# Rework of the opening phase: input and constant load order, scratch layout in the shared `room` tile, raw weight buffering, and timing of the first GLA head's scaling

A Trainium2 kernel in Tile, reviewed for correctness before it was run.

## The reference

~~~python
import jax, jax.numpy as jnp
from jax import lax
import numpy as np
D_MODEL = 2048
BATCH = 1
SEQ = 256
DEPTH = 1
N_META = 16
BLOCK = 128
PAD = BLOCK - N_META
EPS = 1e-6
MASK_VALUE = -1e30
FOX_HEADS = 8
FOX_HEAD_DIM = D_MODEL // 16
FOX_WIDTH = FOX_HEADS * FOX_HEAD_DIM
GLA_HEADS = 4
GLA_KEY_WIDTH = D_MODEL // 2
GLA_VAL_WIDTH = D_MODEL
GLA_DK = GLA_KEY_WIDTH // GLA_HEADS
GLA_DV = GLA_VAL_WIDTH // GLA_HEADS
GLA_RANK = 16
GLA_TAU = 16.0
GLA_CHUNK = 64
D_FF = 4 * D_MODEL
SPLITS = (FOX_WIDTH, FOX_WIDTH, FOX_WIDTH, FOX_HEADS,
          GLA_KEY_WIDTH, GLA_KEY_WIDTH, GLA_VAL_WIDTH, GLA_VAL_WIDTH, GLA_RANK,
          D_MODEL, D_MODEL)
D_IN_PROJ = 3 * FOX_WIDTH + FOX_HEADS + 2 * GLA_KEY_WIDTH + 2 * GLA_VAL_WIDTH + GLA_RANK + 2 * D_MODEL
kernel_name = "fox_gla_gated_hybrid_block"
def rmsnorm(x, g):
    xf = x.astype(jnp.float32)
    y = xf * lax.rsqrt(jnp.mean(xf * xf, axis=-1, keepdims=True) + EPS)
    return (y * g.astype(jnp.float32)).astype(x.dtype)
def split_heads(t, h):
    b, l, _ = t.shape
    return t.reshape(b, l, h, -1).transpose(0, 2, 1, 3)
def forgetting_attention(q, k, v, f_logit, b_forget):
    B, L, _ = q.shape
    Lp = L + PAD
    pad4 = ((0, 0), (0, 0), (PAD, 0), (0, 0))
    qh = jnp.pad(split_heads(q, FOX_HEADS), pad4)
    kh = jnp.pad(split_heads(k, FOX_HEADS), pad4)
    vh = jnp.pad(split_heads(v, FOX_HEADS), pad4)
    log_f = jax.nn.log_sigmoid((f_logit + b_forget).astype(jnp.float32))
    log_f = jnp.pad(log_f.transpose(0, 2, 1), ((0, 0), (0, 0), (PAD, 0)))
    c = jnp.cumsum(log_f, axis=-1)
    scale = FOX_HEAD_DIM ** -0.5
    pos = np.arange(Lp)
    outs = []
    for i in range(Lp // BLOCK):
        q0, q1 = i * BLOCK, (i + 1) * BLOCK
        s = jnp.einsum('bhqd,bhkd->bhqk', qh[:, :, q0:q1], kh[:, :, :q1],
                       preferred_element_type=jnp.float32) * scale
        s = s + c[:, :, q0:q1, None] - c[:, :, None, :q1]
        mask = (pos[None, :q1] <= pos[q0:q1, None]) & (pos[None, :q1] >= PAD)
        s = jnp.where(mask, s, MASK_VALUE)
        p = jax.nn.softmax(s, axis=-1)
        outs.append(jnp.einsum('bhqk,bhkd->bhqd', p.astype(vh.dtype), vh[:, :, :q1]))
    o = jnp.concatenate(outs, axis=2)[:, :, PAD:]
    return o.transpose(0, 2, 1, 3).reshape(B, L, FOX_WIDTH)
def gated_linear_attention(q, k, v, g):
    B, L, _ = q.shape
    Lp = L + PAD
    N, C = Lp // GLA_CHUNK, GLA_CHUNK
    def chunks(t):
        t = jnp.pad(t.astype(jnp.float32), ((0, 0), (PAD, 0), (0, 0)))
        return t.reshape(B, N, C, GLA_HEADS, -1).transpose(0, 3, 1, 2, 4)
    qc = chunks(q) * (GLA_DK ** -0.5)
    kc, vc, gc = chunks(k), chunks(v), chunks(g)
    b = jnp.cumsum(gc, axis=3)
    b_last = b[:, :, :, -1:]
    q_dec = qc * jnp.exp(b)
    k_inv = kc * jnp.exp(-b)
    k_end = kc * jnp.exp(b_last - b)
    causal = np.tril(np.ones((C, C), dtype=bool))
    a = jnp.where(causal, jnp.einsum('bhnck,bhnsk->bhncs', q_dec, k_inv), 0.0)
    o_intra = jnp.einsum('bhncs,bhnsv->bhncv', a, vc)
    def step(S, inp):
        qd, ke, vv, dl = inp
        o = jnp.einsum('bhck,bhkv->bhcv', qd, S)
        S = S * dl[..., None] + jnp.einsum('bhck,bhcv->bhkv', ke, vv)
        return S, o
    S0 = jnp.zeros((B, GLA_HEADS, GLA_DK, GLA_DV), jnp.float32)
    xs = (jnp.moveaxis(q_dec, 2, 0), jnp.moveaxis(k_end, 2, 0), jnp.moveaxis(vc, 2, 0),
          jnp.moveaxis(jnp.exp(b_last[:, :, :, 0]), 2, 0))
    _, o_inter = lax.scan(step, S0, xs)
    o = o_intra + jnp.moveaxis(o_inter, 0, 2)
    return o.transpose(0, 2, 3, 1, 4).reshape(B, Lp, GLA_VAL_WIDTH)[:, PAD:]
def head_rmsnorm(o, g):
    B, L, _ = o.shape
    oh = o.reshape(B, L, GLA_HEADS, GLA_DV)
    oh = oh * lax.rsqrt(jnp.mean(oh * oh, axis=-1, keepdims=True) + EPS)
    return oh.reshape(B, L, GLA_VAL_WIDTH) * g.astype(jnp.float32)
def hybrid_mixer(xn, w_in, b_forget, w_alpha2, b_alpha, gla_norm_g, w_o_fox, w_o_gla, w_out):
    proj = xn @ w_in
    split_points = np.cumsum(SPLITS)[:-1].tolist()
    (fq, fk, fv, ff, gq, gk, gv, gr, ga, gate_fox, gate_gla) = jnp.split(proj, split_points, axis=-1)
    o_fox = forgetting_attention(fq, fk, fv, ff, b_forget)
    g_log = jax.nn.log_sigmoid((ga @ w_alpha2 + b_alpha).astype(jnp.float32)) / GLA_TAU
    o_gla = gated_linear_attention(gq, gk, gv, g_log)
    o_gla = (head_rmsnorm(o_gla, gla_norm_g) * jax.nn.silu(gr.astype(jnp.float32))).astype(xn.dtype)
    y = jax.nn.sigmoid(gate_fox) * (o_fox @ w_o_fox) + jax.nn.sigmoid(gate_gla) * (o_gla @ w_o_gla)
    return y @ w_out
def squared_relu_mlp(xn, w1, w2):
    return jnp.square(jax.nn.relu(xn @ w1)) @ w2
def setup_inputs(seed: int = 0) -> dict:
    key = jax.random.key(seed)
    ks = jax.random.split(key, 16)
    nrm = lambda k, shape, fan_in: jax.random.normal(k, shape, jnp.float32) * (fan_in ** -0.5)
    gain = lambda k, shape: 1.0 + 0.02 * jax.random.normal(k, shape, jnp.float32)
    return {
        "x": jax.random.normal(ks[0], (BATCH, SEQ, D_MODEL), jnp.float32),
        "meta_tokens": jax.random.normal(ks[1], (N_META, D_MODEL), jnp.float32),
        "norm_mix_g": gain(ks[2], (DEPTH, D_MODEL)),
        "w_in": nrm(ks[3], (DEPTH, D_MODEL, D_IN_PROJ), D_MODEL),
        "b_forget": jax.random.uniform(ks[4], (DEPTH, FOX_HEADS), jnp.float32, 1.0, 5.0),
        "w_alpha2": nrm(ks[5], (DEPTH, GLA_RANK, GLA_KEY_WIDTH), GLA_RANK),
        "b_alpha": 0.01 * jax.random.normal(ks[6], (DEPTH, GLA_KEY_WIDTH), jnp.float32),
        "gla_norm_g": gain(ks[7], (DEPTH, GLA_VAL_WIDTH)),
        "w_o_fox": nrm(ks[8], (DEPTH, FOX_WIDTH, D_MODEL), FOX_WIDTH),
        "w_o_gla": nrm(ks[9], (DEPTH, GLA_VAL_WIDTH, D_MODEL), GLA_VAL_WIDTH),
        "w_out": nrm(ks[10], (DEPTH, D_MODEL, D_MODEL), D_MODEL),
        "norm_mlp_g": gain(ks[11], (DEPTH, D_MODEL)),
        "w_ff1": nrm(ks[12], (DEPTH, D_MODEL, D_FF), D_MODEL),
        "w_ff2": nrm(ks[13], (DEPTH, D_FF, D_MODEL), D_FF),
        "final_norm_g": gain(ks[14], (D_MODEL,)),
    }
def reference(x, meta_tokens, norm_mix_g, w_in, b_forget, w_alpha2, b_alpha, gla_norm_g,
              w_o_fox, w_o_gla, w_out, norm_mlp_g, w_ff1, w_ff2, final_norm_g):
    B = x.shape[0]
    meta = jnp.broadcast_to(meta_tokens[None].astype(x.dtype), (B, N_META, D_MODEL))
    h = jnp.concatenate([meta, x], axis=1)
    for l in range(DEPTH):
        h = h + hybrid_mixer(rmsnorm(h, norm_mix_g[l]), w_in[l], b_forget[l], w_alpha2[l],
                             b_alpha[l], gla_norm_g[l], w_o_fox[l], w_o_gla[l], w_out[l])
        h = h + squared_relu_mlp(rmsnorm(h, norm_mlp_g[l]), w_ff1[l], w_ff2[l])
    return rmsnorm(h, final_norm_g)[:, N_META:]
_drawn_inputs = setup_inputs
def setup_inputs(seed=0):
    import zlib
    import numpy as np
    out = dict(_drawn_inputs(seed))
    spreads = {}
    factors = {'norm_mix_g': 3.667,
     'b_alpha': 8.0,
     'gla_norm_g': 8.0,
     'norm_mlp_g': 11.643,
     'final_norm_g': 7.759}
    for name, (base, spread) in spreads.items():
        noise = np.random.default_rng([zlib.crc32(name.encode()), seed]).standard_normal(out[name].shape)
        drawn = base * np.exp(spread * noise) if base else spread * noise
        out[name] = __import__('jax').numpy.asarray(drawn.astype(out[name].dtype))
    for name, factor in factors.items():
        out[name] = (out[name] * factor).astype(out[name].dtype)
    return out
~~~

## The kernel before

This version passed the check below.

~~~python
from contextlib import ExitStack
import concourse.bass as bass
import concourse.tile as tile
from concourse import mybir
from concourse._compat import with_exitstack
F32 = mybir.dt.float32
F32R = mybir.dt.float32r
BF16 = mybir.dt.bfloat16
I32 = mybir.dt.int32
AF = mybir.ActivationFunctionType
ALU = mybir.AluOpType
AX = mybir.AxisListType
PSUM = bass.MemoryType.PSUM
P = 128
D = 2048
KT = D // P
NM = 16
NT = 256
NA = NM + NT
EPS = 1e-6
FOX_H, FOX_D = 8, 128
GLA_H, GLA_DK, GLA_DV = 4, 256, 512
C = 64
R = (NM + C - 1, NM + 3 * C - 1, 2 * P - 1)
G1, G2 = P - NM, 2 * P - NM
Q = NT + (NT - G1) + NM
STACK = ((0, 0), (64, 1), (96, 0))
D_FF = 8192
NG = 4
MASKED = -1e30
BIG = 3.0e38
RAW = 4
NL = 4
O_FQ, O_FK, O_FV, O_FF = 0, 1024, 2048, 3072
O_GQ, O_GK, O_GV, O_GR = 3080, 4104, 5128, 7176
O_GA, O_GF, O_GG = 9224, 9240, 11288
def stream():
    s = []
    for h in range(GLA_H):
        gates = [("in", O_GR + 512 * h + 128 * i, 0) for i in range(4)]
        keys = [("in", O_GK + 256 * h + 128 * i, 0) for i in range(2)]
        queries = [("in", O_GQ + 256 * h + 128 * i, 0) for i in range(2)]
        s += gates + queries + keys if h == 0 else keys + queries
        s += [("in", O_GV + 512 * h + 128 * i, 0) for i in range(4)]
        if h > 0:
            s += gates
    for h in range(FOX_H):
        s += [("in", o + 128 * h, 0) for o in (O_FK, O_FQ, O_FV)]
    for j in range(0, KT, 2):
        s += [("in", O_GF + 128 * j, 0), ("in", O_GG + 128 * j, 0)]
        s += [("in", O_GF + 128 * (j + 1), 0), ("in", O_GG + 128 * (j + 1), 0)]
        s += [("fox", 128 * j, 0)]
        s += [("gla", 128 * j, 0), ("gla", 128 * (j + 1), 0)]
    s += [("out", 128 * j, 0) for j in range(KT)]
    for g in range(NG):
        s += [("ff1", 2048 * g + 128 * j, 0) for j in range(KT)]
        s += [("ff2", 128 * j, 2048 * g) for j in range(KT)]
    return s
@with_exitstack
def trunk(ctx: ExitStack, tc: tile.TileContext, hT, w_small, w_all, consts, w_alpha2, out):
    nc = tc.nc
    serial = [0]
    def nm(s):
        serial[0] += 1
        return f"{s}_{serial[0]}"
    const = ctx.enter_context(tc.tile_pool(name="const", bufs=1))
    keep = ctx.enter_context(tc.tile_pool(name="keep", bufs=1))
    wp = ctx.enter_context(tc.tile_pool(name="wp", bufs=5))
    tmp = ctx.enter_context(tc.tile_pool(name="tmp", bufs=2))
    dram = ctx.enter_context(tc.tile_pool(name="dram", bufs=1, space=bass.MemoryType.DRAM))
    pg = ctx.enter_context(tc.tile_pool(name="pg", bufs=3, space=PSUM))
    px = ctx.enter_context(tc.tile_pool(name="px", bufs=5, space=PSUM))
    cum = ExitStack()
    lin = cum.enter_context(tc.tile_pool(name="lin", bufs=1))
    def bank(pool, s):
        return pool.tile([P, 512], F32, tag="bank", name=nm(s))
    waiting = []
    def later(n, fn):
        waiting.append([n, fn])
    def issued():
        for e in list(waiting):
            e[0] -= 1
            if e[0] <= 0:
                waiting.remove(e)
                e[1]()
    def flush():
        while waiting:
            issued()
    chunk = [0]
    HK = KT // 2
    def pair():
        return wp.tile([P, HK, 2, P], F32R, tag="wt", name=nm("wt"))
    def weight_half(c, i, hi=None):
        raw = wp.tile([P, HK * P], F32, tag="raw", name=nm("raw"), bufs=RAW)
        both = pair()
        lo = both[:, :, 1, :]
        if hi is None:
            hi = both[:, :, 0, :]
        def step(k0, n):
            k = slice(k0, k0 + n)
            cols = slice(k0 * P, (k0 + n) * P)
            nc.sync.dma_start(raw[:, cols], w_all[c][:, i * HK * P + cols.start : i * HK * P + cols.stop])
            r = raw.rearrange("p (k m) -> p k m", m=P)[:, k, :]
            nc.scalar.copy(hi[:, k, :], r)
            nc.vector.tensor_tensor(lo[:, k, :], r, hi[:, k, :].bitcast(F32), op=ALU.subtract)
        return hi, lo, step
    def next_weights(keep_hi=None):
        c = chunk[0]
        chunk[0] += 1
        parts = []
        for i in range(2):
            hi, lo, step = weight_half(c, i, None if keep_hi is None else keep_hi[:, HK * i : HK * (i + 1), :])
            step(0, HK)
            parts.append((hi, lo))
        return lambda k: (parts[k // HK][0][:, k % HK, :], parts[k // HK][1][:, k % HK, :])
    def mac2(ps, hi, lo, x, first, last):
        nc.tensor.matmul(ps, hi, x, start=first, stop=False)
        nc.tensor.matmul(ps[:, 0:NT], lo, x[:, 0, :], start=False, stop=last)
    def gemm2(w, x, k0=0, nk=KT):
        ps = bank(pg, "ps")
        for k in range(nk):
            hi, lo = w(k0 + k)
            mac2(ps, hi, lo, x[k], k == 0, k == nk - 1)
        issued()
        return ps
    def gemm_all(w, x, n=NA):
        ps = bank(pg, "psa")
        for k in range(KT):
            hi, lo = w(k)
            nc.tensor.matmul(ps[:, 0:n], hi, x[:, k, 0, :], start=(k == 0), stop=False)
            nc.tensor.matmul(ps[:, 0:n], lo, x[:, k, 0, :], start=False, stop=False)
            nc.tensor.matmul(ps[:, 0:n], hi, x[:, k, 1, :], start=False, stop=(k == KT - 1))
        issued()
        return ps
    def total(ps, t=None):
        b = tmp.tile([P, NT], F32, tag="evb", name=nm("evb"))
        nc.scalar.copy(b, ps[:, NT:512])
        if t is None:
            t = tmp.tile([P, NT], F32, tag="evt", name=nm("evt"), bufs=4)
        nc.vector.tensor_tensor(t, ps[:, 0:NT], b, op=ALU.add)
        return t
    def split_to(dst_hi, dst_lo, src):
        nc.scalar.copy(dst_hi, src)
        nc.vector.tensor_tensor(dst_lo, src, dst_hi.bitcast(F32), op=ALU.subtract)
    def split(pool, tag, src, bufs=None):
        kw = {} if bufs is None else {"bufs": bufs}
        hi = pool.tile(list(src.shape), F32R, tag=tag + "h", name=nm(tag + "h"), **kw)
        lo = pool.tile(list(src.shape), F32R, tag=tag + "l", name=nm(tag + "l"), **kw)
        split_to(hi, lo, src)
        return hi, lo
    def three(out, lhs, rhs, first, last):
        nc.tensor.matmul(out, lhs[0], rhs[0], start=first, stop=False)
        nc.tensor.matmul(out, lhs[0], rhs[1], start=False, stop=False)
        nc.tensor.matmul(out, lhs[1], rhs[0], start=False, stop=last)
    ones = const.tile([P, NA], F32, name="ones")
    nc.vector.memset(ones, 1.0)
    def root(sums, n, scale):
        v = tmp.tile([P, 3], F32, tag="rv", name=nm("rv"))[:, 0:n]
        nc.vector.tensor_scalar(v, sums, scale, EPS, op0=ALU.mult, op1=ALU.add)
        y = tmp.tile([P, 3], F32, tag="ry", name=nm("ry"))[:, 0:n]
        i = tmp.tile([P, 3], I32, tag="ri", name=nm("ri"))[:, 0:n]
        nc.vector.tensor_scalar(i, v.bitcast(I32), 1, None, op0=ALU.logical_shift_right)
        nc.vector.tensor_scalar(y.bitcast(I32), i, -1.0, 1597463007.0, op0=ALU.mult, op1=ALU.add)
        r = tmp.tile([P, 3], F32, tag="rr", name=nm("rr"))[:, 0:n]
        for _ in range(3):
            nc.vector.tensor_tensor(r, y, y, op=ALU.mult)
            nc.vector.scalar_tensor_tensor(r, r, -0.5, v, op0=ALU.mult, op1=ALU.mult)
            nc.vector.scalar_tensor_tensor(y, r, 1.5, y, op0=ALU.add, op1=ALU.mult)
        return y
    def token_sums(ps, parts, tiles):
        for c, t in enumerate(tiles):
            for i, p in enumerate(parts):
                nc.tensor.matmul(ps[:, c : c + 1], p[:, t : t + P], ones[:, 0:1], start=(i == 0),
                                 stop=(i == len(parts) - 1))
    def spread(ps, y, tiles, n):
        d = tmp.tile([P, NA], F32, tag="diag", name=nm("diag"), bufs=1)[:, 0:n]
        done = 0
        for c, t in enumerate(tiles):
            nc.vector.tensor_scalar(d[:, done : t + P], ident[:, done - t :], y[:, c : c + 1], None,
                                    op0=ALU.mult)
            done = t + P
        nc.tensor.matmul(ps[:, 0:n], ones[:, 0:P], d, start=True, stop=True)
    def operand(pool, name, size, places, tag):
        t = pool.tile([P, size], F32R, tag=tag, name=nm(name))
        rows = []
        for at, gap in places:
            both = t[:, at : at + 2 * gap].rearrange("p (o t) -> p o t", t=gap) if at + 2 * gap <= size else None
            rows.append(both[:, :, 0:NT])
        return rows
    S1, S2 = 10264, 8244
    AT_S1 = [(40 + 512 * k, NT) for k in range(KT)]
    AT_S2 = [(16 + 512 * k, NT) for k in range(KT)]
    h = keep.tile([P, KT, NA + 3], F32, name="h")
    x = keep.tile([P, S1], F32R, tag="s1", name="x")
    x = x[:, 24 : 24 + 640 * KT].rearrange("p (k o t) -> p k o t", o=2, t=320)[:, :, :, 0:NA]
    xt = [x[:, k, :, NM:NA] for k in range(KT)]
    cons = const.tile([P, 425], F32, name="cons")
    ident, scan = cons[:, 0:P], cons[:, P : P + NA]
    ggn, ba, bf = cons[:, 400:416], cons[:, 416:424], cons[:, 424:425]
    room = keep.tile([P, KT * 2 * NT], F32, tag="s2", name="room")
    at_room = [0]
    def take(*shape):
        n = 1
        for d in shape:
            n *= d
        ap = room[:, at_room[0] : at_room[0] + n]
        at_room[0] += n
        if len(shape) == 2:
            ap = ap.rearrange("p (a b) -> p a b", b=shape[1])
        return ap
    wsm = take(KT, 40)
    wa2 = take(1024)
    nc.gpsimd.memset(wa2, 0.0)
    def gain(i, k):
        return h[:, k, NA + i : NA + i + 1]
    NF = 7
    warm = bank(px, "warm")
    first_ps = [bank(pg if c < 3 else px, "ps") for c in range(NF)]
    sqs = [take(4, NA) for _ in range(2)]
    acc = take(4, NA)
    def first_weights(c0, n, k0):
        raw = wp.tile([P, HK * P], F32, tag="raw", name=nm("raw"), bufs=RAW)
        both = pair()[:, 0 : 2 * n].rearrange("p (c k) o m -> p c k o m", k=2)
        hi, lo = both[:, :, :, 0, :], both[:, :, :, 1, :]
        r = raw[:, 0 : 2 * n * P].rearrange("p (c k m) -> p c k m", k=2, m=P)
        def load(k, nk):
            nc.sync.dma_start(r[:, :, k : k + nk, :],
                              w_all[c0 : c0 + n, :, (k0 + k) * P : (k0 + k + nk) * P].rearrange("c p (k m) -> p c k m", m=P))
        def cut(k, nk):
            ks = slice(k, k + nk)
            nc.scalar.copy(hi[:, :, ks, :], r[:, :, ks, :])
            nc.vector.tensor_tensor(lo[:, :, ks, :], r[:, :, ks, :], hi[:, :, ks, :].bitcast(F32), op=ALU.subtract)
        return hi, lo, load, cut
    def load_h(eng, k0, n):
        eng.dma_start(h[:, k0 : k0 + n, :], hT[:, k0 : k0 + n, :])
    def square(q):
        sq = acc if q == 0 else sqs[q % 2]
        nc.scalar.activation(sq, h[:, 4 * q : 4 * q + 4, 0:NA], AF.Square)
        if q:
            nc.vector.tensor_tensor(acc, acc, sq, op=ALU.add)
    stages = {}
    def load_stage(s):
        stages[s] = [first_weights(c0, n, 2 * s) for c0, n in ((0, 4), (4, 3))]
        for k in range(2) if s == 0 else (0,):
            for hi, lo, load, cut in stages[s]:
                load(k, 1 if s == 0 else 2)
    load_h(nc.scalar, 0, 1)
    load_h(nc.scalar, 1, 1)
    for _ in range(5):
        nc.tensor.matmul(warm[:, 0:NT], ones[:, 0:P], ones[:, 0:NT], start=True, stop=True)
    load_stage(0)
    load_h(nc.sync, 2, 2)
    load_stage(1)
    load_h(nc.sync, 4, 4)
    load_stage(2)
    load_h(nc.sync, 8, 8)
    nc.sync.dma_start(cons, consts)
    for s in range(KT // 2):
        if s not in stages:
            load_stage(s)
        wa, wb = stages[s]
        for kk in range(2):
            k = 2 * s + kk
            nc.scalar.activation(x[:, k, 0, :], h[:, k, 0:NA], AF.Identity, scale=gain(0, k))
            nc.vector.scalar_tensor_tensor(x[:, k, 1, :], h[:, k, 0:NA], gain(0, k),
                                           x[:, k, 0, :].bitcast(F32), op0=ALU.mult, op1=ALU.subtract)
            for hi, lo, load, cut in (wa, wb):
                if s == 0:
                    cut(kk, 1)
                elif kk == 0:
                    cut(0, 2)
            at = [(w[0][:, c, kk, :], w[1][:, c, kk, :]) for w, n in ((wa, 4), (wb, 3)) for c in range(n)]
            st, sp = k == 0, k == KT - 1
            for c, (hi, lo) in enumerate(at):
                ps = first_ps[c]
                if c < NF - 1:
                    nc.tensor.matmul(ps, hi, x[:, k, :, NM:NA], start=st, stop=False)
                else:
                    nc.tensor.matmul(ps[:, 0:NA], hi, x[:, k, 0, :], start=st, stop=False)
                    nc.tensor.matmul(ps[:, 0:NA], hi, x[:, k, 1, :], start=False, stop=False)
            for c, (hi, lo) in enumerate(at):
                ps = first_ps[c]
                if c < NF - 1:
                    nc.tensor.matmul(ps[:, 0:NT], lo, x[:, k, 0, NM:NA], start=False, stop=sp)
                else:
                    nc.tensor.matmul(ps[:, 0:NA], lo, x[:, k, 0, :], start=False, stop=sp)
        if s in (2, 3, 4, 5):
            square(s - 2)
    chunk[0] = NF
    nc.sync.dma_start(wsm, w_small)
    for at, lower in STACK:
        nc.sync.dma_start(wa2[at : at + 16], w_alpha2)
    nc.vector.tensor_tensor(acc[:, 0:2, :], acc[:, 0:2, :], acc[:, 2:4, :], op=ALU.add)
    nc.vector.tensor_tensor(acc[:, 0, :], acc[:, 0, :], acc[:, 1, :], op=ALU.add)
    small = []
    for i in range(2):
        both = pair()
        hi, lo = both[:, :, 0, :], both[:, :, 1, :]
        nc.gpsimd.memset(both.bitcast(F32), 0.0)
        ws = wsm[:, HK * i : HK * (i + 1), :]
        for at, n in ((0, 40), (64, 16), (96, 16)):
            to = slice(at, at + n)
            nc.scalar.copy(hi[:, :, to], ws[:, :, 0:n])
            nc.vector.tensor_tensor(lo[:, :, to], ws[:, :, 0:n], hi[:, :, to].bitcast(F32), op=ALU.subtract)
        small.append((hi, lo))
    tiles3 = (0, P, NA - P)
    rb = keep.tile([P, NA], F32, tag="rb", name="rb")
    norm1 = {}
    def norm1_sums():
        norm1["ps"] = bank(px, "prb")
        token_sums(norm1["ps"][:, 300:], [acc[:, 0, :]], tiles3)
        norm1["y"] = root(norm1["ps"][:, 300:303], 3, 1.0 / D)
    def norm1_spread():
        spread(norm1["ps"], norm1["y"], tiles3, NA)
        nc.scalar.copy(rb, norm1["ps"][:, 0:NA])
    rbt = rb[:, NM:NA]
    ga = take(NA)
    fl = ga[32:40]
    fc = take(NA)[32:40]
    stack = lin.tile([P, 1024], F32R, name="stack_w"), lin.tile([P, NA], F32R, name="stack_g")
    decay = [take(2, Q + NA)] + [lin.tile([P, 2, Q + NA], F32, name=f"decay{i}") for i in range(1, GLA_H)]
    def stack_decays():
        w, g = stack
        nc.scalar.copy(w, wa2)
        nc.scalar.copy(g, ga)
        for at, lower in STACK:
            rows = slice(at, at + 16)
            if lower:
                nc.vector.tensor_tensor(w[rows], wa2[rows], w[rows].bitcast(F32), op=ALU.subtract)
            elif at:
                nc.vector.tensor_tensor(g[rows], ga[rows], g[rows].bitcast(F32), op=ALU.subtract)
    def decays(hd):
        if hd == 0:
            stack_decays()
        pz = bank(px, "pz"), bank(px, "pz")
        za, zm = sqs[hd % 2][:, 0:2, :], sqs[hd % 2][:, 2:4, :]
        for i in range(2):
            b = ba[:, 2 * hd + i : 2 * hd + i + 1]
            z = pz[i][:, 0:NA]
            cols = slice(P * (2 * hd + i), P * (2 * hd + i + 1))
            nc.tensor.matmul(z, stack[0][:, cols], stack[1], start=True, stop=True)
            nc.scalar.activation(za[:, i, :], z, AF.Abs, bias=b)
            nc.vector.tensor_scalar(zm[:, i, :], z, b, 0.0, op0=ALU.add, op1=ALU.min)
        nc.scalar.activation(za, za, AF.Exp, scale=-1.0)
        nc.scalar.activation(za, za, AF.Ln, bias=1.0)
        nc.vector.tensor_tensor(zm, zm, za, op=ALU.subtract)
        for i in range(2):
            nc.vector.tensor_tensor_scan(za[:, i, :], ones, zm[:, i, :], 0.0, op0=ALU.mult, op1=ALU.add)
        ref = tmp.tile([P, 2, 3], F32, tag="ref", name=nm("ref"))
        neg = tmp.tile([P, 2, 3], F32, tag="neg", name=nm("neg"))
        nc.vector.tensor_scalar(ref[:, :, 0:2], za[:, :, R[0] : R[1] + 1 : R[1] - R[0]], 1.0 / 16.0, None, op0=ALU.mult)
        nc.vector.tensor_scalar(ref[:, :, 2:3], za[:, :, R[2] : R[2] + 1], 1.0 / 16.0, None, op0=ALU.mult)
        nc.vector.tensor_scalar(neg, ref, -1.0, None, op0=ALU.mult)
        at = 0
        for n, g in ((NT, 0), (NT - G1, 1), (NM, 2)):
            for i in range(2):
                nc.scalar.activation(decay[hd][:, i, at : at + n], za[:, i, NA - n :], AF.Exp, scale=1.0 / 16.0,
                                     bias=neg[:, i, g : g + 1])
            at += n
        for g in range(3):
            t = slice(P * g, min(P * (g + 1), NA))
            for i in range(2):
                nc.scalar.activation(decay[hd][:, i, Q + t.start : Q + t.stop], za[:, i, t], AF.Exp, scale=-1.0 / 16.0,
                                     bias=ref[:, i, g : g + 1])
    fdram = dram.tile([1, FOX_H * NA], F32, name="fdram")
    def forget():
        fa, fm = room[32:40, 0:NA], room[32:40, NA : 2 * NA]
        nc.scalar.activation(fa, fl, AF.Abs, bias=bf[32:40, :])
        nc.vector.tensor_scalar(fm, fl, bf[32:40, :], 0.0, op0=ALU.add, op1=ALU.min)
        nc.scalar.activation(fa, fa, AF.Exp, scale=-1.0)
        nc.scalar.activation(fa, fa, AF.Ln, bias=1.0)
        nc.vector.tensor_tensor(fm, fm, fa, op=ALU.subtract)
        nc.vector.tensor_tensor_scan(fc, ones[32:40, :], fm, 0.0, op0=ALU.mult, op1=ALU.subtract)
        nc.gpsimd.dma_start(fdram.rearrange("o (h t) -> (o h) t", t=NA), fc)
    og_box = []
    def og_tile():
        if not og_box:
            og_box.append(operand(keep, "og", S2, AT_S2, "s2"))
        return og_box[0]
    def gla_gates(ts):
        sg = att.tile([P, 4, NT], F32, tag="sg", name=nm("sg"))
        for i in range(4):
            t = ts[i] if ts else total(gemm2(next_weights(), xt))
            nc.vector.tensor_tensor(t, t, rbt, op=ALU.mult)
            nc.scalar.activation(sg[:, i, :], t, AF.Sigmoid)
            nc.vector.tensor_tensor(sg[:, i, :], sg[:, i, :], t, op=ALU.mult)
        return sg
    def padded(pool, name, cols, dtype=F32):
        t = pool.tile([P, cols], dtype, name=name)
        nc.gpsimd.memset(t if dtype == F32 else t.bitcast(F32), 0.0)
        return t
    at0 = lin.tile([P, NT], F32, name="at0")
    at2 = padded(lin, "at2", 4 * NM)
    v0 = [lin.tile([P, GLA_DV], F32R, name=n) for n in ("v0h", "v0l")]
    v2 = padded(lin, "v2", P)
    diag = padded(lin, "corners", 4 * NM)
    nc.gpsimd.memset(diag[0 : 4 * NM], 1.0)
    for step, base, mult in ((-NM, 0, 1), (NM, 0, -1)):
        d = diag[0 : 4 * NM].rearrange("p (j q) -> p j q", q=NM)
        nc.gpsimd.affine_select(d, d, pattern=[[step, 4], [1 if mult < 0 else 0, NM]], compare_op=ALU.is_ge, fill=0.0,
                                base=base, channel_multiplier=mult)
    def gla_head(hd, sg, ready=None):
        ki = att.tile([P, 2, NA], F32, tag="ki", name=nm("ki"))
        q0 = ready[0] if ready else att.tile([P, 2, NT], F32, tag="qd", name=nm("qd"))
        q1 = att.tile([P, 2, NT - G1], F32, tag="q1", name=nm("q1"))
        q2 = att.tile([P, 2, NM], F32, tag="q2", name=nm("q2"))
        k2 = att.tile([P, 2, 4, NM], F32, tag="k2", name=nm("k2"))
        for i in range(2):
            ps = ready[1] if ready and i == 0 else gemm_all(next_weights(), x)
            nc.vector.tensor_tensor(ki[:, i, :], ps[:, 0:NA], rb, op=ALU.mult)
        for i in range(2):
            t = q0[:, i, :] if ready else total(gemm2(next_weights(), xt))
            nc.vector.scalar_tensor_tensor(q0[:, i, :], t, GLA_DK ** -0.5, rbt, op0=ALU.mult, op1=ALU.mult)
        e = decay[hd]
        nc.vector.tensor_tensor(ki, ki, e[:, :, Q:], op=ALU.mult)
        nc.vector.tensor_copy(k2, ki[:, :, 2 * P :].unsqueeze(2).to_broadcast([P, 2, 4, NM]))
        nc.vector.tensor_tensor(q1, q0[:, :, G1:], e[:, :, NT : Q - NM], op=ALU.mult)
        nc.vector.tensor_tensor(q2, q0[:, :, G2:], e[:, :, Q - NM : Q], op=ALU.mult)
        nc.vector.tensor_tensor(q0, q0, e[:, :, 0:NT], op=ALU.mult)
        at1 = att.tile([P, NT - G1], F32, tag="at1", name=nm("at1"))
        def scores():
            pa = bank(px, "pa")
            p0, p1, p2 = pa[:, 0:NT], pa[:, NT : 2 * NT - G1], pa[0 : 4 * NM, 2 * NT - G1 : Q]
            for dst, k, q in ((p0, ki[:, :, 0:P], q0), (p1, ki[:, :, P : 2 * P], q1),
                              (p2, k2.rearrange("p a j s -> p a (j s)"), q2)):
                for a in range(2):
                    nc.tensor.matmul(dst, k[:, a, :], q[:, a, :], start=(a == 0), stop=(a == 1))
            nc.scalar.copy(at0, p0)
            nc.scalar.copy(at1, p1)
            nc.vector.tensor_tensor(at2[0 : 4 * NM].rearrange("p (j q) -> p j q", q=NM),
                                    p2.unsqueeze(1).to_broadcast([4 * NM, 4, NM]),
                                    diag[0 : 4 * NM].rearrange("p (j q) -> p j q", q=NM), op=ALU.mult)
            for ap, n, base in ((at0[:, 0:G1], G1, NM), (at1[:, 0:P], P, 0)):
                nc.gpsimd.affine_select(ap, ap, pattern=[[1, n]], compare_op=ALU.is_ge, fill=0.0, base=base,
                                        channel_multiplier=-1)
        v1 = att.tile([P, GLA_DV], F32, tag="v1", name=nm("v1"))
        vT = att.tile([P, 4, 2 * P], F32, tag="vT", name=nm("vT"))
        vE = att.tile([P, 4 * NM], F32, tag="vE", name=nm("vE"))
        def turn():
            pv = [bank(px, n) for n in ("p0", "p1", "p2")]
            for i in range(4):
                cols = slice(P * i, P * (i + 1))
                nc.tensor.transpose(pv[0][:, cols], vT[:, i, 0:P], ident)
                nc.tensor.transpose(pv[1][:, cols], vT[:, i, P : 2 * P], ident)
            nc.tensor.transpose(pv[2][0 : 4 * NM, 0:P], vE, ident)
            split_to(*v0, pv[0])
            nc.scalar.copy(v1, pv[1])
            nc.scalar.copy(v2[0 : 4 * NM], pv[2][0 : 4 * NM, 0:P])
        later(4, scores)
        for i in range(4):
            ps = gemm_all(next_weights(), x)
            nc.vector.tensor_tensor(vT[:, i, :], ps[:, 0 : 2 * P], rb[:, 0 : 2 * P], op=ALU.mult)
            nc.vector.tensor_tensor(vE[:, NM * i : NM * (i + 1)], ps[:, 2 * P : NA], rb[:, 2 * P :], op=ALU.mult)
        later(1, turn)
        oT = att.tile([P, 4, NT], F32, tag="oT", name=nm("oT"))
        st = {}
        def outputs():
            a0 = split(att, "a0", at0)
            so = st["so"] = att.tile([P, 4, NT], F32, tag="vT", name=nm("so"))
            po = [bank(px, "po").rearrange("p (j t) -> p j t", t=NT) for _ in range(2)]
            for c in range(4):
                three(po[c // 2][:, c % 2, :], [e[:, P * c : P * (c + 1)] for e in v0], a0, c % 2 == 0, False)
            for i, pj in enumerate(po):
                for j in range(2):
                    v = slice(P * (2 * i + j), P * (2 * i + j + 1))
                    nc.tensor.matmul(pj[:, j, G1:], v1[:, v], at1, start=False, stop=False)
                nc.tensor.matmul(pj[:, :, G2:], v2, at2[:, 2 * NM * i : 2 * NM * (i + 1)], start=False, stop=True)
                nc.scalar.copy(oT[:, 2 * i : 2 * i + 2, :], pj)
                nc.scalar.activation(so[:, 2 * i : 2 * i + 2, :], pj, AF.Square)
            nc.gpsimd.tensor_tensor(so[:, 0:2, :], so[:, 0:2, :], so[:, 2:4, :], op=ALU.add)
            nc.gpsimd.tensor_tensor(so[:, 0, :], so[:, 0, :], so[:, 1, :], op=ALU.add)
        def sums():
            pr = st["pr"] = bank(px, "pr")
            token_sums(pr[:, NT:], [st["so"][:, 0, :]], (0, P))
            st["y"] = root(pr[:, NT : NT + 2], 2, 1.0 / GLA_DV)
        def scale():
            pr = st["pr"]
            spread(pr, st["y"], (0, P), NT)
            for i in range(4):
                j = 4 * hd + i
                nc.vector.scalar_tensor_tensor(oT[:, i, :], oT[:, i, :], ggn[:, j : j + 1], pr[:, 0:NT], op0=ALU.mult,
                                               op1=ALU.mult)
                nc.vector.tensor_tensor(oT[:, i, :], oT[:, i, :], st["sg"][:, i, :], op=ALU.mult)
                split_to(og_tile()[j][:, 0, :], og_tile()[j][:, 1, :], oT[:, i, :])
        later(2, outputs)
        later(3, sums)
        if sg is None:
            sg = gla_gates(None)
            st["sg"] = sg
            scale()
        else:
            st["sg"] = sg
            later(4, scale)
    att = cum.enter_context(tc.tile_pool(name="att", bufs=1, reuse_waits="tile"))
    ts = [total(ps) for ps in first_ps[0:4]]
    qd0 = att.tile([P, 2, NT], F32, tag="qd", name=nm("qd"))
    for i in range(2):
        total(first_ps[4 + i], qd0[:, i, :])
    norm1_sums()
    ps = gemm_all(lambda k: (small[k // HK][0][:, k % HK, :], small[k // HK][1][:, k % HK, :]), x)
    norm1_spread()
    nc.vector.tensor_tensor(ga, ps[:, 0:NA], rb, op=ALU.mult)
    sg0 = gla_gates(ts[0:4])
    table = nc.scalar.preload_act_table_set("natural_log_exp_and_others")
    tc.keep_in_program_order(table)
    def with_table(fn, *args):
        with tc.issue_after(table.ins):
            fn(*args)
    for hd in range(GLA_H):
        later(1 + 3 * hd, lambda hd=hd: with_table(decays, hd))
    later(3 * GLA_H - 1, lambda: with_table(forget))
    gla_head(0, sg0, (qd0, first_ps[NF - 1]))
    for hd in range(1, GLA_H):
        gla_head(hd, None)
    flush()
    og = og_tile()
    cum.close()
    late = ctx.enter_context(tc.tile_pool(name="late", bufs=1, reuse_waits="tile"))
    of = late.tile([P, FOX_H, 2, NT], F32R, name="of")
    oft = [of[:, k] for k in range(FOX_H)]
    fox = ExitStack()
    att = fox.enter_context(tc.tile_pool(name="fox", bufs=2, reuse_waits="tile"))
    BL = ((0, NM + P, 0), (1, NA, NM + P))
    vcs = [padded(late, f"vc{i}", P) for i in range(2)]
    pcs = [padded(late, f"pc{i}", NM) for i in range(2)]
    def forget_sums(hd):
        t = att.tile([P, NA], F32, tag="negc", name=nm("negc"))
        nc.gpsimd.dma_start(t, fdram[:, NA * hd : NA * (hd + 1)].to_broadcast([P, NA]))
        return t
    sums = [forget_sums(0)]
    def fox_head(hd):
        fk = att.tile([P, NA], F32, tag="fk", name=nm("fk"))
        fq = att.tile([P, NT], F32, tag="fq", name=nm("fq"))
        ps = gemm_all(next_weights(), x)
        nc.vector.tensor_tensor(fk, ps[:, 0:NA], rb, op=ALU.mult)
        t = total(gemm2(next_weights(), xt))
        nc.vector.scalar_tensor_tensor(fq, t, FOX_D ** -0.5, rbt, op0=ALU.mult, op1=ALU.mult)
        fks, fqs = split(att, "fks", fk, 1), split(att, "fqs", fq[:, P:], 1)
        pr_ = att.tile([P, 416], F32, tag="pr", name=nm("pr"))
        st = att.tile([P, 8], F32, tag="st", name=nm("st"))
        nc0 = att.tile([P, NM + P], F32, tag="nc0", name=nm("nc0"))
        negc = sums[hd]
        if hd + 1 < FOX_H:
            sums.append(forget_sums(hd + 1))
        nc.gpsimd.tensor_copy(nc0[:, 0:NM], negc[:, 0:NM])
        for dst, src in ((nc0[:, NM:], negc[:, NM : NM + P]), (negc[:, NM + P :],) * 2):
            nc.gpsimd.affine_select(dst, src, pattern=[[-1, P]], compare_op=ALU.is_ge, fill=MASKED, base=0,
                                    channel_multiplier=1)
        def scores():
            pq = bank(px, "pq")
            for b, n, at0 in BL:
                s = pq[:, at0 : at0 + n]
                if b == 0:
                    nc.tensor.matmul(s, fq[:, 0:P], fk[:, 0:n], start=True, stop=True)
                else:
                    three(s, fqs, fks, True, True)
                pp = pr_[:, at0 : at0 + n]
                nc.vector.tensor_tensor_reduce(pp, s, nc0 if b == 0 else negc, -1.0, BIG, op0=ALU.add, op1=ALU.min,
                                               accum_out=st[:, b : b + 1])
                nc.scalar.activation(pp, pp, AF.Exp, scale=-1.0, bias=st[:, b : b + 1],
                                     accum_out=st[:, 2 + b : 3 + b])
            nc.vector.reciprocal(st[:, 4:6], st[:, 2:4])
            for b, n, at0 in BL:
                pp = pr_[:, at0 : at0 + n]
                nc.vector.tensor_scalar(pp, pp, st[:, 4 + b : 5 + b], None, op0=ALU.mult)
        later(1, scores)
        ps = gemm_all(next_weights(), x)
        vT = att.tile([P, NA], F32, tag="vT", name=nm("vT"))
        nc.vector.tensor_tensor(vT, ps[:, 0:NA], rb, op=ALU.mult)
        va, pa = [], []
        vb = att.tile([P, P], F32, tag="vb", name=nm("vb"))
        vc, pc = vcs[hd % 2], pcs[hd % 2]
        pT = att.tile([P, NM + P], F32, tag="pT", name=nm("pT"))
        nc.gpsimd.memset(pT[:, 0:NM], 0.0)
        def turn_v():
            pv = bank(px, "pv")
            nc.tensor.transpose(pv[:, 0:P], vT[:, 0:P], ident)
            nc.tensor.transpose(pv[:, P : 2 * P], vT[:, P : 2 * P], ident)
            nc.tensor.transpose(pv[0:NM, 2 * P : 3 * P], vT[:, 2 * P :], ident)
            va.extend(split(att, "va", pv[:, 0:P]))
            nc.scalar.copy(vb, pv[:, P : 2 * P])
            nc.scalar.copy(vc[0:NM, :], pv[0:NM, 2 * P : 3 * P])
        def turn_p():
            pt, pu = bank(px, "pt"), bank(px, "pu")
            q1 = NM + P
            nc.tensor.transpose(pt[:, 0:P], pr_[:, q1 + P : q1 + 2 * P], ident)
            nc.tensor.transpose(pt[:, P : 2 * P], pr_[:, 0:P], ident)
            nc.tensor.transpose(pt[:, 2 * P : 3 * P], pr_[:, q1 : q1 + P], ident)
            nc.tensor.transpose(pu[0:NM, 0:P], pr_[:, P : P + NM], ident)
            nc.tensor.transpose(pu[0:NM, P : 2 * P], pr_[:, q1 + 2 * P : q1 + NA], ident)
            nc.scalar.copy(pT[:, NM:], pt[:, 0:P])
            pa.extend(split(att, "pa", pt[:, P : 3 * P], 1))
            nc.vector.tensor_copy(pT[0:NM, 0:NM], pu[0:NM, P - NM : P])
            nc.vector.tensor_copy(pc[0:NM, :], pu[0:NM, 2 * P - NM : 2 * P])
        def out_v():
            po = bank(px, "pof")
            three(po[:, 0:NT], va, pa, True, False)
            nc.tensor.matmul(po[:, P - NM : NT], vb, pT, start=False, stop=False)
            nc.tensor.matmul(po[:, NT - NM : NT], vc, pc, start=False, stop=True)
            nc.scalar.copy(of[:, hd, 0, :], po[:, 0:NT])
            nc.vector.tensor_tensor(of[:, hd, 1, :], po[:, 0:NT], of[:, hd, 0, :].bitcast(F32),
                                    op=ALU.subtract)
        later(1, turn_v)
        later(2, turn_p)
        later(3, out_v)
    for hd in range(FOX_H):
        fox_head(hd)
    def gate():
        t = total(gemm2(next_weights(), xt))
        nc.gpsimd.tensor_tensor(t, t, rbt, op=ALU.mult)
        s = late.tile([P, NT], F32, tag="gate", name=nm("gate"), bufs=6)
        nc.scalar.activation(s, t, AF.Sigmoid)
        return s
    ahead = [gate() for _ in range(4)]
    flush()
    fox.close()
    mix = ExitStack()
    yf = mix.enter_context(tc.tile_pool(name="mix", bufs=1, reuse_waits="tile")).tile([P, KT, NT], F32, name="yf")
    for j0 in range(0, KT, 2):
        gates = ahead if j0 == 0 else [gate() for _ in range(4)]
        w = next_weights()
        for j in range(2):
            t = total(gemm2(w, oft, k0=8 * j, nk=8))
            nc.vector.tensor_tensor(gates[2 * j], gates[2 * j], t, op=ALU.mult)
        for j in range(2):
            t = total(gemm2(next_weights(), og))
            nc.vector.tensor_tensor(t, gates[2 * j + 1], t, op=ALU.mult)
            nc.vector.tensor_tensor(yf[:, j0 + j, :], gates[2 * j], t, op=ALU.add)
    y = operand(keep, "y", S1, AT_S1, "s1")
    for j in range(KT):
        split_to(y[j][:, 0, :], y[j][:, 1, :], yf[:, j, :])
    mix.close()
    gat = ctx.enter_context(tc.tile_pool(name="gat", bufs=2, reuse_waits="tile"))
    ht = h[:, :, NM:NA]
    x2 = operand(keep, "x2", S2, AT_S2, "s2")
    def square_sum(j, acc):
        if j == 0:
            nc.scalar.activation(acc, ht[:, j, :], AF.Square)
        else:
            sq = gat.tile([P, NT], F32, tag="hsq", name=nm("hsq"))
            nc.scalar.activation(sq, ht[:, j, :], AF.Square)
            nc.gpsimd.tensor_tensor(acc, acc, sq, op=ALU.add)
    def add_residual(j, ps):
        b = tmp.tile([P, NT], F32, tag="evb", name=nm("evb"))
        nc.scalar.copy(b, ps[:, NT:512])
        nc.vector.tensor_tensor(ht[:, j, :], ps[:, 0:NT], ht[:, j, :], op=ALU.add)
        nc.vector.tensor_tensor(ht[:, j, :], ht[:, j, :], b, op=ALU.add)
    def fast_root(sums, n):
        v = tmp.tile([P, 3], F32, tag="rv", name=nm("rv"))[:, 0:n]
        nc.vector.tensor_scalar(v, sums, 1.0 / D, EPS, op0=ALU.mult, op1=ALU.add)
        q = tmp.tile([P, 3], F32, tag="rq", name=nm("rq"))[:, 0:n]
        nc.scalar.activation(q, v, AF.Sqrt)
        y = tmp.tile([P, 3], F32, tag="ry", name=nm("ry"))[:, 0:n]
        nc.vector.reciprocal(y, q)
        r = tmp.tile([P, 3], F32, tag="rr", name=nm("rr"))[:, 0:n]
        nc.vector.tensor_tensor(r, y, y, op=ALU.mult)
        nc.vector.scalar_tensor_tensor(r, r, -0.5, v, op0=ALU.mult, op1=ALU.mult)
        nc.vector.scalar_tensor_tensor(y, r, 1.5, y, op0=ALU.add, op1=ALU.mult)
        return y
    acc2 = gat.tile([P, NT], F32, tag="acc", name="acc2", bufs=1)
    for j in range(KT):
        add_residual(j, gemm2(next_weights(), y))
        nc.scalar.activation(x2[j][:, 0, :], ht[:, j, :], AF.Identity, scale=gain(1, j))
        nc.vector.scalar_tensor_tensor(x2[j][:, 1, :], ht[:, j, :], gain(1, j),
                                       x2[j][:, 0, :].bitcast(F32), op0=ALU.mult, op1=ALU.subtract)
        square_sum(j, acc2)
    r2b = keep.tile([P, NT], F32, tag="rb", name="r2b")
    box = {}
    def norm2_sums():
        box["ps"] = bank(px, "pn")
        token_sums(box["ps"][:, NT:], [acc2], (0, P))
        box["y"] = root(box["ps"][:, NT : NT + 2], 2, 1.0 / D)
    def norm2_spread():
        spread(box["ps"], box["y"], (0, P), NT)
        nc.scalar.copy(r2b, box["ps"][:, 0:NT])
    later(1, norm2_sums)
    later(2, norm2_spread)
    def relu2(a, f, ps):
        t = total(ps)
        nc.vector.scalar_tensor_tensor(t, t, 0.0, r2b, op0=ALU.max, op1=ALU.mult)
        s = gat.tile([P, NT], F32, tag="asq", name=nm("asq"))
        nc.vector.tensor_tensor(s, t, t, op=ALU.mult)
        split_to(a[f][:, 0, :], a[f][:, 1, :], s)
    acc = gat.tile([P, NT], F32, tag="acc", name="acc3", bufs=1)
    for g in range(NG):
        a = operand(keep, "a", S1, AT_S1, "s1")
        held = []
        for f in range(KT):
            ps = gemm2(next_weights(), x2)
            if g == 0 and f == 0:
                held.append(ps)
                continue
            if g == 0 and f == 1:
                relu2(a, 0, held.pop())
            relu2(a, f, ps)
        last = g == NG - 1
        for j in range(KT - NL if last else KT):
            add_residual(j, gemm2(next_weights(), a))
            if last:
                square_sum(j, acc)
                nc.scalar.activation(ht[:, j, :], ht[:, j, :], AF.Identity, scale=gain(2, j))
                if j == 0:
                    tc.keep_in_program_order(nc.scalar.preload_act_table_set("sqrt_and_others"))
    whi = keep.tile([P, NL, KT, P], F32R, tag="s2", name="whi_last")
    ends = []
    for n in range(NL):
        j, ps = KT - NL + n, bank(pg if n < 3 else px, "ps")
        w = next_weights(whi[:, n])
        for k in range(KT):
            nc.tensor.matmul(ps[:, 0:NT], w(k)[1], a[k][:, 0, :], start=(k == 0), stop=(k == KT - 1))
        nc.vector.tensor_tensor(ht[:, j, :], ps[:, 0:NT], ht[:, j, :], op=ALU.add)
        ends.append((j, w, ps))
    def half(t0, between):
        tok = slice(t0, t0 + P)
        for n, (j, w, ps) in enumerate(ends):
            for k in range(KT):
                nc.tensor.matmul(ps[:, NT:], w(k)[0], a[k][:, :, tok], start=(k == 0), stop=(k == KT - 1))
            between[n]()
            b = tmp.tile([P, P], F32, tag="evb", name=nm("evb"))
            nc.scalar.copy(b, ps[:, NT + P :])
            nc.vector.tensor_tensor(ht[:, j, tok], ps[:, NT : NT + P], ht[:, j, tok], op=ALU.add)
            nc.vector.tensor_tensor(ht[:, j, tok], ht[:, j, tok], b, op=ALU.add)
            sq = gat.tile([P, P], F32, tag="sq", name=nm("sq"))
            nc.scalar.activation(sq, ht[:, j, tok], AF.Square)
            nc.scalar.activation(ht[:, j, tok], ht[:, j, tok], AF.Identity, scale=gain(2, j))
            if n < NL - 1:
                nc.gpsimd.tensor_tensor(acc[:, tok], acc[:, tok], sq, op=ALU.add)
        return sq
    pn = [bank(px, "pn3") for _ in range(2)]
    box = {}
    def root_of(i, sq):
        tok = slice(P * i, P * (i + 1))
        nc.tensor.matmul(pn[i][:, P : P + 1], acc[:, tok], ones[:, 0:1], start=True, stop=False)
        nc.tensor.matmul(pn[i][:, P : P + 1], sq, ones[:, 0:1], start=False, stop=True)
        box[i] = fast_root(pn[i][:, P : P + 1], 1)
    def finish(i, r, pieces):
        tok = slice(P * i, P * (i + 1))
        j0 = 0
        for n, eng in pieces:
            o = ht[:, j0 : j0 + n, tok]
            eng.tensor_tensor(o, o, r[:, 0:P].unsqueeze(1).to_broadcast([P, n, P]), op=ALU.mult)
            (nc.sync if i == 0 else nc.scalar).dma_start(out[i][:, j0 : j0 + n, :], o)
            j0 += n
    v, p, none = nc.vector, nc.gpsimd, lambda: None
    sq = half(0, [none] * NL)
    def finish0():
        r = gat.tile([P, P], F32, tag="r", name="r_half", bufs=1)
        spread(pn[0], box[0], (0,), P)
        nc.scalar.copy(r, pn[0][:, 0:P])
        finish(0, r, ((2, p), (2, p), (4, p), (4, p), (4, p)))
    sq = half(P, [lambda: root_of(0, sq)] + [none] * (NL - 3) + [finish0, none])
    root_of(1, sq)
    spread(pn[1], box[1], (0,), P)
    finish(1, pn[1], ((2, v), (2, v), (4, v), (4, v), (4, v)))
def kernel(**inputs):
    import numpy as np
    import concourse.bacc as bacc
    from concourse.bass_utils import run_bass_kernel_spmd
    a = {k: np.asarray(v, order="C") for k, v in inputs.items()}
    f32 = np.float32
    def tiled(v):
        return np.ascontiguousarray(v.reshape(-1, P).T)
    def kxm(w):
        k, m = w.shape
        return w.reshape(k // P, P, m).transpose(1, 0, 2)
    w_in = a["w_in"][0]
    mats = {"in": w_in, "out": a["w_out"][0], "fox": a["w_o_fox"][0], "gla": a["w_o_gla"][0],
            "ff1": a["w_ff1"][0], "ff2": a["w_ff2"][0]}
    blocks = stream()
    w_all = np.empty((len(blocks), P, D), f32)
    for i, (name, c, r) in enumerate(blocks):
        m = mats[name]
        dst = w_all[i].reshape(P, KT, P)
        if name == "fox":
            dst[:, 0:8] = kxm(m[:, c : c + P])
            dst[:, 8:16] = kxm(m[:, c + P : c + 2 * P])
        else:
            dst[:] = kxm(m[r : r + D, c : c + P])
    small = np.zeros((D, 40), f32)
    small[:, 0:16] = w_in[:, O_GA : O_GA + 16]
    small[:, 32:40] = w_in[:, O_FF : O_FF + 8]
    hT = np.concatenate([a["meta_tokens"], a["x"][0]], axis=0).T
    gains = np.stack([a["norm_mix_g"][0], a["norm_mlp_g"][0], a["final_norm_g"]], axis=1)
    consts = np.zeros((P, 425), f32)
    consts[:, 0:P] = np.eye(P, dtype=f32)
    consts[:, P : P + NA] = 1.0
    consts[:, [P] + [P + NM + C * i for i in range(4)]] = 0.0
    consts[:, 400:416] = tiled(a["gla_norm_g"][0])
    consts[:, 416:424] = tiled(a["b_alpha"][0])
    consts[32:40, 424] = a["b_forget"].reshape(FOX_H)
    arrays = {
        "hT": np.ascontiguousarray(kxm(np.concatenate([hT, gains], axis=1))),
        "w_small": np.ascontiguousarray(kxm(small)),
        "w_all": w_all,
        "consts": consts,
        "w_alpha2": a["w_alpha2"][0],
    }
    nc = bacc.Bacc("TRN2", target_bir_lowering=False, num_devices=1)
    args = [nc.dram_tensor(f"{k}_dram", v.shape, mybir.dt.from_np(v.dtype), kind="ExternalInput").ap()
            for k, v in arrays.items()]
    out = nc.dram_tensor("out_dram", (2, P, KT, P), F32, kind="ExternalOutput").ap()
    with tile.TileContext(nc, schedule_with_timeline_sim=True) as tc:
        trunk(tc, *args, out)
    r = run_bass_kernel_spmd(nc, [{f"{k}_dram": v for k, v in arrays.items()}], core_ids=[0])
    o = r.results[0]["out_dram"]
    return np.ascontiguousarray(o.transpose(0, 3, 2, 1)).reshape(1, NT, D)
~~~

## The change

The change deepens the raw weight ring from four to five buffers. The space comes from moving the second head's decay table out of the `lin` pool into `room`, on top of the norm accumulator `acc`, which is dead by then. The hidden state is loaded two k-tiles at a time beside the weight stage that uses them, and the constants come after the opening loop, so early DMA time goes to what the first matmuls need. The first head's output scaling is postponed so that `og` takes over the slot only after the last use of `room`.

~~~diff
--- before.py
+++ after.py
@@ -28,9 +28,9 @@
 D_FF = 8192
 NG = 4
 MASKED = -1e30
 BIG = 3.0e38
-RAW = 4
+RAW = 5
 NL = 4
 O_FQ, O_FK, O_FV, O_FF = 0, 1024, 2048, 3072
 O_GQ, O_GK, O_GV, O_GR = 3080, 4104, 5128, 7176
 O_GA, O_GF, O_GG = 9224, 9240, 11288
@@ -216,9 +216,14 @@
     NF = 7
     warm = bank(px, "warm")
     first_ps = [bank(pg if c < 3 else px, "ps") for c in range(NF)]
     sqs = [take(4, NA) for _ in range(2)]
+    ga, fc = take(NA), take(NA)
+    decay = [take(2, Q + NA)]
+    at_acc = at_room[0]
     acc = take(4, NA)
+    at_room[0] = at_acc
+    decay.append(take(2, Q + NA))
     def first_weights(c0, n, k0):
         raw = wp.tile([P, HK * P], F32, tag="raw", name=nm("raw"), bufs=RAW)
         both = pair()[:, 0 : 2 * n].rearrange("p (c k) o m -> p c k o m", k=2)
         hi, lo = both[:, :, :, 0, :], both[:, :, :, 1, :]
@@ -248,16 +253,14 @@
     load_h(nc.scalar, 1, 1)
     for _ in range(5):
         nc.tensor.matmul(warm[:, 0:NT], ones[:, 0:P], ones[:, 0:NT], start=True, stop=True)
     load_stage(0)
-    load_h(nc.sync, 2, 2)
-    load_stage(1)
-    load_h(nc.sync, 4, 4)
-    load_stage(2)
-    load_h(nc.sync, 8, 8)
-    nc.sync.dma_start(cons, consts)
+    for s in range(1, 3):
+        load_h(nc.sync, 2 * s, 2)
+        load_stage(s)
     for s in range(KT // 2):
         if s not in stages:
+            load_h(nc.sync, 2 * s, 2)
             load_stage(s)
         wa, wb = stages[s]
         for kk in range(2):
             k = 2 * s + kk
@@ -287,8 +290,9 @@
         if s in (2, 3, 4, 5):
             square(s - 2)
     chunk[0] = NF
     nc.sync.dma_start(wsm, w_small)
+    nc.sync.dma_start(cons, consts)
     for at, lower in STACK:
         nc.sync.dma_start(wa2[at : at + 16], w_alpha2)
     nc.vector.tensor_tensor(acc[:, 0:2, :], acc[:, 0:2, :], acc[:, 2:4, :], op=ALU.add)
     nc.vector.tensor_tensor(acc[:, 0, :], acc[:, 0, :], acc[:, 1, :], op=ALU.add)
@@ -313,13 +317,11 @@
     def norm1_spread():
         spread(norm1["ps"], norm1["y"], tiles3, NA)
         nc.scalar.copy(rb, norm1["ps"][:, 0:NA])
     rbt = rb[:, NM:NA]
-    ga = take(NA)
-    fl = ga[32:40]
-    fc = take(NA)[32:40]
+    fl, fc = ga[32:40], fc[32:40]
     stack = lin.tile([P, 1024], F32R, name="stack_w"), lin.tile([P, NA], F32R, name="stack_g")
-    decay = [take(2, Q + NA)] + [lin.tile([P, 2, Q + NA], F32, name=f"decay{i}") for i in range(1, GLA_H)]
+    decay += [lin.tile([P, 2, Q + NA], F32, name=f"decay{i}") for i in range(2, GLA_H)]
     def stack_decays():
         w, g = stack
         nc.scalar.copy(w, wa2)
         nc.scalar.copy(g, ga)
@@ -489,9 +491,9 @@
             st["sg"] = sg
             scale()
         else:
             st["sg"] = sg
-            later(4, scale)
+            later(8, scale)
     att = cum.enter_context(tc.tile_pool(name="att", bufs=1, reuse_waits="tile"))
     ts = [total(ps) for ps in first_ps[0:4]]
     qd0 = att.tile([P, 2, NT], F32, tag="qd", name=nm("qd"))
     for i in range(2):
~~~

## The check

The check is the build for the chip, then a run in the instruction-level simulator with its race detector on. The run must end, and the outputs must be finite and agree with the reference within bounds. The ways it can end:

A. it passes
B. a data race: two accesses to the same memory (SBUF, PSUM or DRAM) that nothing orders, a PSUM bank conflict among them
C. a semaphore race: a wait that different increments can meet, or an increment or clear that is not ordered with a wait and can change what the wait sees
D. deadlock or hang: instructions wait on each other for ever, whether the build finds the cycle, the simulator stops, or the run times out
E. NaN or inf turns up in an output or on the way
F. wrong values: finite, but they differ from the reference by more than the check allows
G. a read of memory that was never written or still holds another tile's data, or an access out of bounds
H. the build refuses the kernel: no space, an operand or instruction that the hardware rules do not allow, or a check of the builder such as low-precision accumulation
I. the chip stops the program with an error

## The review, before the run

**Loads of `h` against its readers (least trusted).**
- Before the change, all sixteen k-tiles were requested before the loop, the last by `load_h(nc.sync, 8, 8)`.
- Now k = 0 and 1 come through the scalar queue, and `for s in range(1, 3)` brings 2–5.
- Trips s = 3 to 7 each bring only `load_h(nc.sync, 2 * s, 2)`.

The matmul operands are safe, because trip s reads only k = 2s and 2s+1, including their gain columns.

The second reader is `square(q)`, which reads `h[:, 4 * q : 4 * q + 4, 0:NA]`. It is called at the end of a trip by the unchanged `if s in (2, 3, 4, 5): square(s - 2)`:

| trip | call | reads k | requested so far |
|---|---|---|---|
| 2 | square(0) | 0–3 | 0–5 |
| 3 | square(1) | 4–7 | 0–7 |
| 4 | square(2) | 8–11 | 0–9 |
| 5 | square(3) | 12–15 | 0–11 |

At s = 4, tiles 10 and 11 have no earlier write. At s = 5, none of tiles 12–15 does.

Tile follows the order of the code. It therefore sees the later DMAs as writes after a read and makes them wait for the Square. Scheduling cannot repair this, because the dependency holds the load back.

`h` has its own slot in `keep`, and nothing wrote those bytes before, so the simulator holds NaN there. If that read goes through, `acc` takes it up, and `norm1_sums` would carry it into `rb` and everything after. The squares needed trips 5 and 7 or later for q = 2 and q = 3.

**`room` layout.** The offsets are `wsm` 0–640, `wa2` to 1664, `sqs` to 3840, `ga` and `fc` to 4384, `decay[0]` to 5760, `acc` 5760–6848 and `decay[1]` 5760–7136. All are under 8192. `decay[1]` is first written in `decays(1)`, after `norm1_sums` has read `acc`. Both are views of one tile, so the reuse is ordered. `forget` uses columns 0–544, inside the dead `wsm`.

**Handover of `room` to `og`.** Counting `issued()` calls from `gla_head(0)`:
- Decays run at 1, 4, 7 and 10, and `forget` at 11.
- Head 1 reads `decay[1]` after call 9.
- `later(8, scale)` is registered after call 5 and fires at 13, past every use of `room`.

No wait cycle is seen.

**Head 0 tiles held longer.** `oT`, `sg`, `y` and the `pr` bank live until call 13. Head 1 first writes `sg` after call 14, `oT` at 15 and the next root at 16. With `pr` held, `decays(3)` needs two more of the five `px` banks. `scale` precedes head 1's `scores` in the waiting list.

**SBUF.** The raw ring grows by 4096 bytes per partition and `lin` shrinks by 5504. Fixed pools take about 164.7 kB of the roughly 213 kB usable. `lin` plus `att` is about 45.6 kB, and `late` plus `fox` about 46.3 kB, against 48.3 kB left. The fit is tight but holds.

**Constants.** `cons` is now loaded after the loop. Its readers (`ident`, `ba`, `bf`, `ggn`) all come later in the code. Of the constants, the loop uses only the gains stored in `h`.

**Raw ring.** Six raw tiles are requested ahead over five slots. The sixth waits for stage 0's cut, which depends only on earlier DMAs.

**Races and semaphores.** No manual semaphore is used. The late `h` writes are ordered behind the premature reads, so this is an uninitialised read rather than a race.

The remaining doubt is whether the failure is reported as the unwritten read or as the NaN it brings.

A 3%, B 1%, C 0%, D 2%, E 28%, F 2%, G 62%, H 2%, I 0%.

Forecast: G.

## The result

The version read memory that it had not written, or went out of bounds.

~~~text
RuntimeError: Attempt to read data for sbuf tensor h_80 (id: 7) accessed memory that's partially uninitialized
~~~

## The repair

A later version passed the same check. Against the failing version:

~~~diff
--- before.py
+++ after.py
@@ -287,8 +287,8 @@
                     nc.tensor.matmul(ps[:, 0:NT], lo, x[:, k, 0, NM:NA], start=False, stop=sp)
                 else:
                     nc.tensor.matmul(ps[:, 0:NA], lo, x[:, k, 0, :], start=False, stop=sp)
-        if s in (2, 3, 4, 5):
-            square(s - 2)
+        if s % 2:
+            square(s // 2)
     chunk[0] = NF
     nc.sync.dma_start(wsm, w_small)
     nc.sync.dma_start(cons, consts)
~~~

## Why

**The fault.** The change moved the loads of k-tiles 6 to 15 of `h` into the loop and left the squaring schedule where it was. The failing version loads `h` as follows:

- `load_h(nc.scalar, 0, 1)` and `load_h(nc.scalar, 1, 1)` bring k-tiles 0 and 1.
- `for s in range(1, 3):` with `load_h(nc.sync, 2 * s, 2)` brings k-tiles 2 to 5 before the main loop.
- Inside the loop, for s = 3 to 7, `load_h(nc.sync, 2 * s, 2)` brings two k-tiles per trip.

So by the end of trip s, for s of 2 or more, the loads placed in the code cover k-tiles 0 to 2s+1. The matmuls and the cuts of `x` in trip s use only k = 2s and 2s+1, so they are covered.

`square(q)` is a different reader. It reads `h[:, 4 * q : 4 * q + 4, 0:NA]`, four k-tiles at once, and was still called by `if s in (2, 3, 4, 5):` with `square(s - 2)`. It therefore needs k-tiles up to 4(s − 2)+3 = 4s − 5.

- Trip 2 needs up to 3 and has up to 5.
- Trip 3 needs up to 7 and has up to 7.
- Trip 4 needs up to 11 and has up to 9, so tiles 10 and 11 are missing.
- Trip 5 needs up to 15 and has up to 11, so tiles 12 to 15 are all missing.

In the version before, `load_h(nc.sync, 8, 8)` stood ahead of the loop, and the same schedule was covered.

Dependencies follow code order. A DMA that comes later in the code than a Square over the same bytes is a write after a read and is held behind it, so no schedule could supply the data in time. `h` has its own tag in a pool with one buffer, and nothing but these loads writes it before the squares; `add_residual` writes it only much later. The simulator met never-written bytes of `h_80` and stopped.

**Which read it was.** The message names the tensor and not the instruction. "Partially uninitialized" fits `square(2)`, which covers tiles 8 and 9 (written) and 10 and 11 (not). `square(3)` reads nothing that any earlier load wrote, and Tile may reorder ready work. Which of the two reached the simulator first is not strictly settled.

**The repair.** Its single hunk replaces the schedule with `if s % 2:` and `square(s // 2)`. The squares now run in trips 1, 3, 5 and 7 for q = 0, 1, 2 and 3.

- Trip 1 reads tiles 0–3 and 0–5 are loaded.
- Trip 3 reads 4–7 and 0–7 are loaded.
- Trip 5 reads 8–11 and 0–11 are loaded.
- Trip 7 reads 12–15 and 0–15 are loaded.

Every square now follows its loads in the code, so a real dependency makes it wait for them. This is a cure and not a silencing of the check, because the same data are squared and summed and only the trip changes. The first square still initialises `acc`, and the sum of its four groups still follows the loop.

The rest of the failing change stays in the version that passed: `RAW = 5`, the overlay of `decay[1]` on `acc`, the later load of `cons`, and `later(8, scale)`. None of these caused the failure. Moving the loads back ahead of the loop would also cover the old schedule (not run).

## On a chip

Yes, by the code: the Squares would run before the loads of k-tiles 10 to 15 and take whatever SBUF held there, so the sums of squares over 768 of the 2048 features, and with them `rb` and the outputs, would most likely be wrong, and nothing in the code would signal it. No chip run is shown.

## The review in hindsight

The review named the fault and chose the right letter. The deciding step was to treat `square(q)` as a second reader of `h`, apart from the matmuls, and to tabulate each call against what had been requested: "At s = 4, tiles 10 and 11 have no earlier write. At s = 5, none of tiles 12–15 does."

It also closed the way out through scheduling, noting that the later DMAs are "writes after a read". Its remark that q = 2 and q = 3 needed "trips 5 and 7 or later" is the schedule that the repair uses for those two groups.

Its safe verdicts on the `room` overlay, the constants, the raw ring and the delayed `scale` agree with the repaired version, which keeps all four and passes. Its byte counts for SBUF are not confirmed by any figure shown; the run shows only that the build fits. The doubt between G and E was settled by the simulator refusing the read itself.

## What to carry to other kernels

When a load is moved from ahead of a loop into its trips, list every reader of that buffer, not only the one the load was paired with, and compare the highest index each reads in a trip with the highest index loaded by then. A reader that works on larger groups than the load does may need a later trip. Dependency tracking by code order will not rescue a read placed before its load: it makes the load wait for the read.
